# A change to a kernel

A Trainium2 kernel in raw Bass. Each change is traced through the code before it is run; then its result is given, and at the end why.

## The inputs

From the reference program:

~~~python
D_MODEL = 1024
BATCH = 1
SEQ = 1024
DEPTH = 2
GLA_HEADS = 4
GLA_DK = 64
GLA_DV = 128
GLA_GATE_RANK = 16
GLA_TAU = 16.0
GLA_CHUNK = 64
MLA_HEADS = 4
MLA_NOPE = 128
MLA_ROPE = 64
MLA_V = 128
MLA_Q_RANK = 256
MLA_KV_RANK = 128
ROPE_THETA = 10000.0
ATTN_BLOCK = 128
D_GLA = GLA_HEADS * GLA_DV
D_MLA = MLA_HEADS * MLA_V
D_MIX = D_GLA + D_MLA
D_FF = 4 * D_MODEL
N_MOD = 6
RMS_EPS = 1e-6
IN_SIZES = (GLA_HEADS * GLA_DK, GLA_HEADS * GLA_DK, D_GLA, D_GLA, GLA_GATE_RANK,
            MLA_Q_RANK, MLA_KV_RANK, MLA_ROPE)
D_IN = sum(IN_SIZES)
DEPTH_2 = 1
CHUNK = 64
EPS = 1e-6
D_MIX_2 = D_MODEL
HEAD_DIM = 64
A_WIDTH = 3 * D_MIX_2 // 8
A_HEADS = A_WIDTH // HEAD_DIM
A_BLOCK = 128
B_WIDTH = 3 * D_MIX_2 // 8
B_HEADS = B_WIDTH // HEAD_DIM
CONV_WIDTH = 4
LRU_C = 8.0
C_WIDTH = D_MIX_2 - A_WIDTH - B_WIDTH
C_GROUP_DIM = 16
C_GROUPS = C_WIDTH // C_GROUP_DIM
C_STATE = 64
OFF_A_U = 0
OFF_A_V = OFF_A_U + A_WIDTH
OFF_B_X = OFF_A_V + A_WIDTH
N_GROUPS = 4
TOP_K = 2
def setup_inputs(seed=0):
    out = dict(first_inputs(seed))
    for name, value in second_inputs(seed + 1).items():
        if name != "x":
            out[name + "_2"] = value
    return out
def setup_inputs(seed=0):
    import zlib
    import numpy as np
    out = dict(_drawn_inputs(seed))
    spreads = {}
    factors = {'gla_out_norm': 5.075,
     'q_a_norm': 8.0,
     'kv_a_norm': 7.131,
     'q_norm_nope': 8.0,
     'k_norm_nope': 8.0,
     'q_norm_rope': 8.0,
     'k_norm_rope': 8.0,
     'norm_mix_g_2': 4.18,
     'a_v_norm_g_2': 8.0,
     'a_spatial_b_2': 8.0,
     'b_conv_b_2': 4.822,
     'b_rg_b_2': 8.0,
     'b_ig_b_2': 8.0,
     'c_a_re_2': 8.0,
     'c_glu_b_2': 8.0,
     'mix_out_norm_g_2': 5.119,
     'norm_ffn_g_2': 4.619,
     'router_group_b_2': 7.712,
     'router_expert_b_2': 23.343,
     'final_norm_g_2': 8.302}
    for name, (base, spread) in spreads.items():
        noise = np.random.default_rng([zlib.crc32(name.encode()), seed]).standard_normal(out[name].shape)
        drawn = base * np.exp(spread * noise) if base else spread * noise
        out[name] = jnp.asarray(drawn.astype(out[name].dtype))
    for name, factor in factors.items():
        out[name] = (out[name] * factor).astype(out[name].dtype)
    return out
~~~

## The kernel

This version passes the check below. Parts that the changes do not touch are left out, as marked.

~~~python
import numpy as np
import concourse.bass as bass
from concourse import mybir
ALU = mybir.AluOpType
ACT = mybir.ActivationFunctionType
AX = mybir.AxisListType
F32 = mybir.dt.float32
F32R = mybir.dt.float32r
I32 = mybir.dt.int32
P = 128
S, D, DEPTH = 1024, 1024, 2
NT, KC = S // P, D // P
# ... lines 13 to 33 left out
NG, EPG = 4, 4
NE = NG * EPG
D_EXP = 512
BLOCK = 64
STEPS = -(-((1024 * 2 + NE * (BLOCK - 1)) // BLOCK) // 2)
NB = 2 * STEPS
NROWS = NB * BLOCK
LOGITS = NG + NE
# ... lines 42 to 57 left out
def constants():
# ... lines 59 to 62 left out
    for v in range(LEVELS):
        half = 2 ** v
        same = p // (2 * half) == f // (2 * half)
        c[:, K_LEVEL + v * P:K_LEVEL + (v + 1) * P] = same & (p // half % 2 == 0) & (f // half % 2 == 1)
# ... lines 67 to 80 left out
    def up(self, *key, by=1):
        self.n += by
        self.k.values[(self.name, *key)] = self.n
        return self.sem, by
    def dma(self, *key):
        return self.up(*key, by=16)
    def at(self, *key):
        if self.k.known:
            return self.sem, self.k.known[(self.name, *key)]
        return self.sem, 1
# ... lines 91 to 100 left out
    def up(self):
        return self.steps.up(self.steps.n)
# ... lines 103 to 105 left out
    def wait_ge(self, *counts):
        for sem, value in counts:
            if self.seen.get(sem.name, 0) < value:
                self.seen[sem.name] = value
                self.api.wait_ge(sem, value)
class Area:
    def __init__(self, arena, at=0):
        self.arena, self.at = arena, at
# ... lines 114 to 130 left out
def at(i, n=P):
    return slice(i * n, (i + 1) * n)
def flat(ap):
    return ap.rearrange("p a n -> p (a n)")
class Kit:
    def __init__(self, nc, dram, known):
        self.nc, self.d, self.known, self.values = nc, dram, known, {}
        self.S = Signals(self)
# ... lines 139 to 145 left out
        self.const = nc.alloc_sbuf_tensor("const", [P, K_END], F32)
        self.arena = self.memory("arena", ARENA)
        self.scratch = nc.alloc_sbuf_tensor("scratch", [P, 1024], F32)
        self.stat = nc.alloc_sbuf_tensor("stat", [P, 64], F32)
        self.pos_i = nc.alloc_sbuf_tensor("pos_i", [P, NT], I32)
        self.cond = nc.alloc_sbuf_tensor("cond", [P, KC], F32)
        self.cos = nc.alloc_sbuf_tensor("cos", [P, NT, HALF_ROPE], F32)
        self.sin = nc.alloc_sbuf_tensor("sin", [P, NT, HALF_ROPE], F32)
        self.mod = nc.alloc_sbuf_tensor("mod", [P, DEPTH, 2, 2, KC], F32)
        self.gate = nc.alloc_sbuf_tensor("gate", [P, 2, D], F32)
        self.small = nc.alloc_sbuf_tensor("small", [P, 1024], F32)
    def memory(self, name, words):
        self.starts[name] = -(-self.nc.sbuf_base // 32) * 32
        return self.nc.alloc_sbuf_tensor(name, [P, words], F32)
    def rounded(self, view):
# ... lines 161 to 165 left out
        return bass.AP(self.twins[key], 0, ((words, P), *view.ap[1:]))
    def c(self, at, n=P):
# ... lines 168 to 184 left out
def sine_angle(k, angle, shift, tmp):
# ... lines 186 to 188 left out
    c2 = float(np.float32(TWO_PI - c1))
    c3 = float(TWO_PI - c1 - c2)
# ... lines 191 to 211 left out
    nc, d, S_ = k.nc, k.d, k.S
# ... lines 213 to 215 left out
    V = k.setup = Views()
    n = NT * HALF_ROPE
    A = Area(k.arena, 0)
    V.pos, V.angle = A.take(NT), A.take(n)
    V.tmp = [[A.take(n), A.take(n)] for _ in range(2)]
    V.cond_wide = shaped(k.scratch[:, 512:512 + KC * 32], (KC, 32))
def dve_condition(k):
    nc, S_, D_ = k.nc, k.S, k.dve
# ... lines 224 to 233 left out
    nc, S_, D_, V = k.nc, k.S, k.dve, k.setup
# ... lines 235 to 244 left out
    nc, S_, A_, V = k.nc, k.S, k.act, k.setup
# ... lines 246 to 249 left out
    nc, S_, A_, V = k.nc, k.S, k.act, k.setup
# ... lines 251 to 270 left out
    V = k.ada_unit = Views()
    V.w, V.acc, V.bias = A.take(KC, P), [A.take(P) for _ in range(2)], A.take(P)
def ada_arrived(k, n):
    S_ = k.S
# ... lines 275 to 278 left out
    nc, S_, E, d = k.nc, k.S, k.sp, k.d
# ... lines 280 to 297 left out
    S_, E = k.S, k.dve
# ... lines 299 to 314 left out
    S_, E, n = k.S, k.dve, q // 2
# ... lines 316 to 330 left out
def pe_ada_sum(k, place, l, m):
    S_, E = k.S, k.pe
    i = place.pieces[m]
    acc, what = place.acc[m % 2], ada_part(i)[1]
# ... lines 335 to 337 left out
    if what == 2:
# ... lines 339 to 343 left out
def dve_ada_take(k, place, l, m):
    S_, E, v = k.S, k.dve, k.nc.vector
    i = place.pieces[m]
    part, what, n = ada_part(i)
    E.wait_ge(S_.ada_pe.at("sum", l, i))
    if what == 2:
        ins = v.tensor_copy(k.gate[:, part, at(n, PIECE)], k.ps[7])
    else:
        ins = v.tensor_scalar_add(k.mod[:, l, part, what, 4 * n:4 * n + 4], k.ps[7][:, 0:4], float(what))
# ... lines 353 to 357 left out
    nc, S_, E, V, d = k.nc, k.S, k.sp, k.ada_unit, k.d
# ... lines 359 to 362 left out
    S_, E, V = k.S, k.dve, k.ada_unit
# ... lines 364 to 373 left out
    S_, E, V = k.S, k.pe, k.ada_unit
# ... lines 375 to 383 left out
def dve_ada_unit_take(k, l, u):
    S_, E, v = k.S, k.dve, k.nc.vector
    part, what, n = ada_part(u // 4)
    first = unit_column(u)
    E.wait_ge(S_.ada_pe.at("unit", l, min(3 * (u // 3) + 2, UNITS[-1])))
    if what == 2:
        ins = v.tensor_copy(k.gate[:, part, at(4 * n + u % 4)], k.ps[7][:, first:first + P])
    else:
        c = 4 * n + u % 4
        ins = v.tensor_scalar_add(k.mod[:, l, part, what, c:c + 1], k.ps[7][:, first:first + 1], float(what))
# ... lines 394 to 401 left out
def pe_first_rows(k, m):
    S_, E, place = k.S, k.pe, k.ada[0]
# ... lines 404 to 409 left out
    ins.then_inc(*S_.ada_pe.up("rows", m))
# ... lines 411 to 422 left out
def dve_first_rows(k, m):
    S_, E, place = k.S, k.dve, k.ada[0]
    i = place.pieces[m]
    E.wait_ge(ada_bias_arrived(k, place, m).at(0, i), S_.ada_pe.at("rows", m))
# ... lines 427 to 440 left out
    V = k.mix = Views()
    ring = Area(k.weights.rearrange("p a b -> p (a b)"))
    V.kT, V.val = ring.take(MH, S), ring.take(NT, MH * MV)
    A = Area(k.arena, 8192)
    V.w_qk, V.w_am, V.w_v, V.w_o = A.take(KC, 512), A.take(KC, GR + 448), A.take(KC, 512), A.take(KC, 512)
    V.rt = A.take(2, MH + 1, HALF_ROPE)
    V.first_q = V.rt.rearrange("p a h f -> p (a h f)")[:, 0:P]
    A = Area(k.arena, 0)
    V.decay, V.ql, V.kl = A.take(LEVELS, 2, P), A.take(LEVELS, 2, P), A.take(LEVELS, 2, P)
    V.attn, V.qh, V.kn = A.take(GH, P), A.take(MH * (NOPE + ROPE)), A.take(MH * NOPE)
    V.pe_in, V.pe_rot, V.eb = A.take(MH + 1, ROPE), A.take(MH + 1, ROPE), A.take(2, P)
    A = Area(k.arena, 24576)
    V.xt, V.xn = A.take(D), A.take(D)
    V.go, V.vt, V.o, V.o_sq = (A.take(GH * DV) for _ in range(4))
    V.hT, V.wkv_up = A.take(KC, P), A.take(MH * (NOPE + MV))
    V.qk, V.ga, V.z, V.la, V.b = A.take(4, P), A.take(P), A.take(2, P), A.take(2, P), A.take(2, P)
    V.ebl, V.m_q = A.take(2, P), A.take(QR + KVR)
    V.wq_up, V.w_gate, V.qe = A.take(2, MH * (NOPE + ROPE)), A.take(GH * DK), A.take(2, P)
    V.kd, V.kdn, V.state, V.mT, V.q_out = A.take(2, P), A.take(2, P), A.take(2, 2 * DV), A.take(3, P), A.take(MH, P)
    A = Area(k.arena, 36864)
    V.kpeT, V.qpe_out = A.take(S), A.take(MH, P)
    k.kT, k.kpeT, k.val = V.kT, V.kpeT, V.val
    V.tmp = k.scratch[:, 0:MH * (NOPE + ROPE)]
    g = k.small
    V.qa_g, V.kva_g, V.qn_g, V.kn_g, V.bg, V.out_g = g[:, 0:2], g[:, 2:3], g[:, 3:4], g[:, 4:5], g[:, 5:7], g[:, 8:8 + DV]
    V.pe_g = g[:, 256:256 + (MH + 1) * ROPE].rearrange("p (h r) -> p h r", r=ROPE)
    V.q3, V.t3, V.kn3, V.o3, V.go3 = (x.rearrange("p (h n) -> p h n", h=MH) for x in (V.qh, V.tmp, V.kn, V.o, V.go))
    V.attn4 = V.attn.rearrange("p (a g) n -> p a g n", a=2)
def side(a):
# ... lines 470 to 472 left out
def before_mixer(k, E, l):
    S_ = k.S
    if l == 0:
        E.wait_ge(S_.ada_dve.at("take", 0, 3))
    else:
        E.wait_ge(S_.ff_pe.at("down", l - 1, FFC - 1, NT - 1, 1), S_.ff_dve.at("down", l - 1, FFC - 1, NT - 1, 1))
# ... lines 479 to 481 left out
    S_ = k.S
# ... lines 483 to 493 left out
    S_, row = k.S, gain_row(k)
# ... lines 495 to 498 left out
    S_, E, row, one = k.S, k.pe, gain_row(k), k.const[0:1, K_ONE:K_ONE + P]
# ... lines 500 to 505 left out
    S_, E, V, v, got = k.S, k.dve, k.mix, k.nc.vector, k.ps[7]
# ... lines 507 to 515 left out
    S_, V, d = k.S, k.mix, k.d
# ... lines 517 to 528 left out
    nc, S_, V, d = k.nc, k.S, k.mix, k.d
# ... lines 530 to 532 left out
def sp_mixer_weights(k, l):
    nc, S_, E, V, d = k.nc, k.S, k.sp, k.mix, k.d
# ... lines 535 to 543 left out
    if l > 0:
        E.wait_ge(S_.ff_pe.at("down", l - 1, FFC - 2, NT - 1, 1))
    nc.sync.dma_start(V.wkv_up, d["w_kv_up"][l]).then_inc(*S_.kv_up_in.dma(l))
def sp_first_x(k, l):
    nc, S_, E, V = k.nc, k.S, k.sp, k.mix
# ... lines 549 to 552 left out
    nc, S_, E, V = k.nc, k.S, k.sp, k.mix
# ... lines 554 to 558 left out
    nc, S_, E, V, d = k.nc, k.S, k.sp, k.mix, k.d
# ... lines 560 to 571 left out
    nc, S_, E, V, st = k.nc, k.S, k.pool, k.mix, k.stat
# ... lines 573 to 593 left out
    S_, E, V = k.S, k.pe, k.mix
# ... lines 595 to 602 left out
    S_, E, V = k.S, k.pe, k.mix
# ... lines 604 to 613 left out
    S_, E, V = k.S, k.pe, k.mix
# ... lines 615 to 622 left out
    S_, E, V = k.S, k.pe, k.mix
# ... lines 624 to 633 left out
    S_, E, V = k.S, k.pe, k.mix
# ... lines 635 to 640 left out
    V = k.mix
    k.mm(k.ps[5], [(V.hT[:, c, :], V.w_o[:, c, :]) for c in range(GATE_FIRST, KC)], start=False).then_inc(*k.S.mix_pe.up("go", l, t))
def pe_level(k, l, t, lv):
    S_, E, V = k.S, k.pe, k.mix
# ... lines 645 to 663 left out
    V = k.mix
    k.mm(k.ps[4][:, 0:448], [(V.hT[:, c, :], V.w_am[:, c, GR:GR + 448]) for c in range(KC)]).then_inc(*k.S.mix_pe.up("m", l, t))
def pe_mixer(k, l):
    S_, E, V, ps = k.S, k.pe, k.mix, k.ps
    out, made, read = S_.mix_pe, S_.mix_act, S_.mix_dve
    if l > 0:
        E.wait_ge(S_.ff_dve.at("down", l - 1, FFC - 1, NT - 1, 1))
# ... lines 671 to 773 left out
    S_, E, V = k.S, k.act, k.mix
# ... lines 775 to 777 left out
    k.nc.scalar.activation(V.xn, V.xt, ACT.Square, accum_out=k.stat[:, 0:1]).then_inc(*S_.mix_act.up("sq_x", l, t))
# ... lines 779 to 781 left out
    S_, E, V = k.S, k.act, k.mix
# ... lines 783 to 791 left out
    S_, E, V = k.S, k.act, k.mix
# ... lines 793 to 797 left out
    S_, E, V = k.S, k.act, k.mix
# ... lines 799 to 804 left out
def act_mixer(k, l):
    nc, S_, E, V, d, st = k.nc, k.S, k.act, k.mix, k.d, k.stat
# ... lines 807 to 814 left out
    for t in range(NT):
# ... lines 816 to 821 left out
        s.activation(V.la, V.la, ACT.Exp, scale=-1.0).then_inc(*E.up())
# ... lines 823 to 826 left out
        s.activation(V.go, k.ps[5], ACT.Exp, scale=-1.0).then_inc(*E.up())
        go = E.last
        E.wait_ge(inverse)
        s.activation(V.la, V.la, ACT.Ln, bias=1.0).then_inc(*out.up("ln", l, t))
        E.wait_ge(go)
        s.activation(V.go, V.go, ACT.Ln, bias=1.0).then_inc(*E.up())
# ... lines 833 to 844 left out
        s.activation(V.go, V.go, ACT.Exp, scale=-1.0).then_inc(*out.up("go", l, t))
# ... lines 846 to 885 left out
        r = side(t // (NT // 2))
# ... lines 887 to 898 left out
    S_, E, V = k.S, k.dve, k.mix
# ... lines 900 to 902 left out
    S_, E, V = k.S, k.dve, k.mix
# ... lines 904 to 910 left out
def dve_level(k, l, t, lv):
    S_, E, V = k.S, k.dve, k.mix
    out = S_.mix_dve
    E.wait_ge(S_.mix_pe.at("level", l, t, lv), out.at("level", l, t, lv - 1) if lv else out.at("diag", l, t))
    mask = spread(k.c(K_LEVEL + lv * P).unsqueeze(1).unsqueeze(1), P, 2, 2, P).bitcast(I32)
# ... lines 916 to 918 left out
    nc, S_, E, V, st = k.nc, k.S, k.dve, k.mix, k.stat
# ... lines 920 to 1035 left out
def attention_views(k):
    V = k.att = Views()
    A = Area(k.arena, 8192)
    V.qT, V.qpeT = [A.take(S) for _ in range(2)], [A.take(S) for _ in range(2)]
    V.prob = [A.take(S) for _ in range(2)]
    V.probT = [A.take(NT, P) for _ in range(2)]
    V.out = [A.take(MV) for _ in range(2)]
    V.scale = float((NOPE + ROPE) ** -0.5)
# ... lines 1044 to 1059 left out
    S_ = k.S
# ... lines 1061 to 1064 left out
def sp_first_queries(k, l):
    nc, S_, E, V, d = k.nc, k.S, k.sp, k.att, k.d
# ... lines 1067 to 1069 left out
    nc.sync.dma_start(V.qpeT[0][side(1), 512:n], d["qpe_all"][0][:, 512:n]).then_inc(*queries_arrived(k, 0).dma())
    nc.sync.dma_start(V.qpeT[0][side(0), 0:n], d["qpe_all"][0][:, 0:n]).then_inc(*queries_arrived(k, 0).dma(l, 0))
def sp_queries(k, l, h):
    nc, V, d = k.nc, k.att, k.d
    nc.sync.dma_start(V.qT[h % 2], d["q_all"][h]).then_inc(*queries_arrived(k, h).dma())
    nc.sync.dma_start(V.qpeT[h % 2][side(1), 512:], d["qpe_all"][h][:, 512:]).then_inc(*queries_arrived(k, h).dma())
    nc.sync.dma_start(V.qpeT[h % 2][side(0)], d["qpe_all"][h]).then_inc(*queries_arrived(k, h).dma(l, h))
def sp_attention(k, l):
    nc, S_, E, V, d = k.nc, k.S, k.sp, k.att, k.d
    place, O = k.ada_att[l], k.outs
# ... lines 1080 to 1110 left out
def pe_scores(k, l, n):
    S_, E, V = k.S, k.pe, k.att
# ... lines 1113 to 1125 left out
    for a, cols in enumerate(parts):
        i = k.mm(sc[:, cols], [(V.qpeT[h % 2][side(a), at(qt)], k.kpeT[side(a), cols])], start=False)
    i.then_inc(*S_.att_pe.up("scores", l, n))
def pe_prob_turn(k, l, n):
    S_, E, V = k.S, k.pe, k.att
# ... lines 1131 to 1141 left out
    S_, E, V = k.S, k.pe, k.att
# ... lines 1143 to 1165 left out
    S_, E, V = k.S, k.dve, k.att
# ... lines 1167 to 1179 left out
    S_, E, V = k.S, k.dve, k.att
# ... lines 1181 to 1199 left out
    S_, E, V = k.S, k.act, k.att
# ... lines 1201 to 1210 left out
    S_, E, V = k.S, k.act, k.att
# ... lines 1212 to 1217 left out
    S_, E, V = k.S, k.act, k.att
# ... lines 1219 to 1233 left out
    A, V = Area(k.arena), Views()
    k.outs = V
    V.x, V.hT, hi = A.take(NT, D), A.take(KC, S), A.take(KC, S)
    V.h_hi, V.h_lo = k.rounded(hi), k.rounded(V.hT)
    V.w = A.take(KC, D)
    A.skip(KC * 256)
    V.xn, V.tmp, V.mixed = A.take(D), A.take(D), A.take(D)
# ... lines 1241 to 1468 left out
def ff_views(k):
# ... lines 1470 to 1476 left out
    up, down = A.take(KC * 256), A.take(2 * D)
    V.up_hi, V.down_hi = k.rounded(shaped(up, (KC, 256))), [k.rounded(shaped(w, (2, D))) for w in (down, up)]
# ... lines 1479 to 1501 left out
def ff_bank_read(k, l, u):
    up, n, j = ff_use(u - 7)
    return k.S.ff_act.at("relu", l, n, j) if up else k.S.ff_dve.at("down", l, n, j // 2, j % 2)
# ... lines 1505 to 1512 left out
def sp_down(k, l, n):
    wd = k.d["w_mlp_down"][l].rearrange("(c k p) n -> c p k n", p=P, k=2)
    k.nc.sync.dma_start(k.ff.down_w[down_slot(n)], wd[n]).then_inc(*ff_arrived(k, down_slot(n)).dma("down", l, n))
# ... lines 1516 to 1519 left out
def sp_ff(k, l):
# ... lines 1521 to 1524 left out
    for n in range(2, FFC + 1):
# ... lines 1526 to 1534 left out
        else:
            E.wait_ge(S_.ff_pe.at("down", l, m - 2, NT - 1, 1))
# ... lines 1537 to 1544 left out
    for t in range(NT):
        E.wait_ge(S_.ff_dve.at("down", l, FFC - 1, t, 1))
# ... lines 1547 to 1563 left out
def act_down_high(k, l, n):
# ... lines 1565 to 1568 left out
    elif n > 0:
        E.wait_ge(S_.ff_pe.at("down", l, n - 1, NT - 1, 1))
    k.nc.scalar.activation(down_high(k, n), V.down_w[down_slot(n)], ACT.Copy).then_inc(*S_.ff_act.up("down_hi", l, n))
def act_ff(k, l):
# ... lines 1573 to 1576 left out
    for n in range(FFC + 1):
        if n > 1:
            act_down_high(k, l, n - 1)
        if n < FFC:
            b = n % 2
            for j in range(4):
# ... lines 1583 to 1586 left out
                if n >= 2:
                    E.wait_ge(pe.at("down", l, n - 2, NT - 1, 1))
# ... lines 1589 to 1609 left out
def dve_down_weights(k, l, n):
    S_, E, V = k.S, k.dve, k.ff
    v, w = k.nc.vector, V.down_w[down_slot(n)]
    E.wait_ge(ff_arrived(k, down_slot(n)).at("down", l, n))
# ... lines 1614 to 1616 left out
def dve_ff(k, l):
# ... lines 1618 to 1621 left out
    for n in range(FFC + 1):
# ... lines 1623 to 1631 left out
        if n > 0:
            m = n - 1
            for j in range(16):
                t, half = j // 2, j % 2
                xs = V.x[:, t, at(half, 512)]
                E.wait_ge(pe.at("down", l, m, t, half))
                if m > 0:
                    E.wait_ge(out.at("down", l, m - 1, t, half))
                v.tensor_tensor(xs, xs, ff_bank(k, down_use(m) + j), ALU.add).then_inc(*out.up("down", l, m, t, half))
# ... lines 1641 to 1667 left out
def pe_down(k, l, n):
# ... lines 1669 to 1671 left out
    for j in range(16):
        t, half, u = j // 2, j % 2, down_use(n) + j
        tok, cols = at(t), at(half, 512)
        if u >= 7:
            E.wait_ge(ff_bank_read(k, l, u))
        i = k.split_mm(ff_bank(k, u), [(V.u_hi[b][:, c, tok], V.u_lo[b][:, c, tok], down_hi[:, c, cols], V.down_lo[slot][:, c, cols]) for c in range(2)])
        i.then_inc(*S_.ff_pe.up("down", l, n, t, half))
# ... lines 1679 to 1689 left out
def second_views(k):
# ... lines 1691 to 1693 left out
    V.w_a, V.ws, V.vg, V.rows = A.take(KC, 2 * AW), A.take(AH, P), A.take(AW), A.take(P)
# ... lines 1695 to 1747 left out
    V.multi, V.upto, V.again, V.less = A.take(NE, NT), A.take(NE, NT), A.take(NE, NT), A.take(P)
# ... lines 1749 to 1751 left out
    V.hot = k.small[:, 256:256 + NT * 2 * NE].rearrange("p (t a e) -> p t a e", t=NT, a=2)
    V.gate = k.small[:, 544:544 + 2 * NT].rearrange("p (t a) -> p t a", a=2)
LAST = DEPTH - 1
def ff_done(k):
    return k.S.ff_dve.at("down", LAST, FFC - 1, NT - 1, 1)
# ... lines 1757 to 1762 left out
def sp_second_ahead(k):
# ... lines 1764 to 1767 left out
    for src, n, _ in V.pieces:
        s.dma_start(V.rows[row:row + n], src).then_inc(*S_.cols_in.dma())
# ... lines 1770 to 1773 left out
    E.wait_ge(S_.ff_pe.at("down", LAST, FFC - 2, NT - 1, 1))
    for g in (3, 0, 1):
        sp_feature_weights(k, g)
def sp_gating(k):
    k.sp.wait_ge(k.S.ff_pe.at("down", LAST, FFC - 1, NT - 1, 1), ff_done(k))
# ... lines 1779 to 1787 left out
def pe_gat_features(k, t):
    S_, E, V = k.S, k.pe, k.gat
    E.wait_ge(S_.gat_dve.at("h", t, 1))
    for n, what in enumerate("uv"):
        E.wait_ge(S_.gat_act.at(what, t - 1) if t > 0 else S_.gat_dve.at("wsT"))
        k.mm(k.ps[2 + n][:, 0:AW], [(k.hT2[:, c, at(t)], V.w_a[:, c, at(n, AW)]) for c in range(KC)]).then_inc(*S_.gat_pe.up(what, t))
# ... lines 1794 to 1806 left out
def pe_gating(k):
    S_, E, V = k.S, k.pe, k.gat
    E.wait_ge(ff_done(k), S_.cols_in.at())
    k.turn([(k.ps[5][:, 0:V.n_rows], V.rows[0:V.n_rows])]).then_inc(*S_.gat_pe.up("cols"))
# ... lines 1811 to 1824 left out
def act_gat_norm(k, t):
    S_, E, V = k.S, k.act, k.gat
    E.wait_ge(S_.ff_dve.at("down", LAST, FFC - 1, t, 1))
    if t >= 2:
        E.wait_ge(S_.gat_pe.at("turn", t - 2, 1))
    else:
        E.wait_ge(S_.ff_pe.at("down", LAST, FFC - 2, NT - 1, 1))
# ... lines 1832 to 2127 left out
def sp_ssm_inputs(k):
# ... lines 2129 to 2133 left out
    for a in range(2):
        r = at(a, 64)
        s.dma_start(lam[2][r], d["c_log_dt_2"][0].rearrange("(t a) -> a t", a=2)[a].partition_broadcast(64), allow_slow_non_contiguous=True).then_inc(*S_.lam_in.dma())
        for n, part in enumerate(("re", "im")):
            s.dma_start(V.B[r, n], d[f"c_b_{part}_2"][0].rearrange("(q a) p c -> a p q c", a=2)[a]).then_inc(*S_.lam_in.dma())
    for n, part in enumerate(("re", "im")):
        for h in range(2):
            src = d[f"c_c_{part}_2"][0].rearrange("(h g) c p -> h (g c) p", h=2)[h]
# ... lines 2142 to 2322 left out
def pe_ssm_in(k):
    S_, E, V = k.S, k.pe, k.ssm
    E.wait_ge(S_.ssm_dve.at("w_in", 7), S_.feat_dve.at(7, 1), S_.ssm_dve.at("mix"))
    for h in range(2):
        for r in range(2):
            for s in range(CHUNK):
                for q in range(4):
                    rows = at(q, 32)
                    i = k.nc.tensor.matmul(k.ps[q][:, at(2 * h + r)], V.w_in[rows, h, r, s, :], V.x[rows, h, s, :], start=s == 0, stop=s == CHUNK - 1)
# ... lines 2332 to 2481 left out
def sp_route(k):
# ... lines 2483 to 2492 left out
    sp_first_expert(k, "down")
# ... lines 2494 to 2548 left out
def pe_route(k):
# ... lines 2550 to 2568 left out
    k.mm(k.ps[4][:, 0:NE], [(k.c(K_ONE), V.upto[:, :, NT - 1])]).then_inc(*S_.rt_pe.up("counts"))
# ... lines 2570 to 2701 left out
    v.tensor_tensor(V.t4, val, wide(out_max, 4), ALU.is_equal).then_inc(*E.up())
    E.wait_ge(E.last)
    v.scalar_tensor_tensor(V.t4, V.t4, -64.0, iota4, ALU.mult, ALU.add).then_inc(*E.up())
    E.wait_ge(E.last)
    v.tensor_reduce(V.idx, V.t4, AX.X, ALU.min).then_inc(*E.up())
    E.wait_ge(E.last)
    v.scalar_tensor_tensor(out_hot, iota4, -64.0, wide(V.idx, 4), ALU.add, ALU.is_equal).then_inc(*E.up())
def dve_route_tables(k):
    E, v, V = k.dve, k.nc.vector, k.rt
    v.tensor_copy(V.iota4, k.c(K_IOTA, 4))
    v.tensor_scalar_add(V.less, k.c(K_BEFORE), -1.0)
    v.tensor_scalar(V.again, spread(k.c(K_IOTA, NT).unsqueeze(1), P, NE, NT), 0.5, None, ALU.is_gt)
    v.tensor_reduce(V.fold, k.ident().rearrange("p (g b) -> p b g", g=4), AX.X, ALU.add).then_inc(*E.up())
def dve_route(k):
    S_, E, V = k.S, k.dve, k.rt
    v = k.nc.vector
    before_route(k, E)
    dve_rt_norms(k, 0)
    dve_rt_residual(k, 0)
    dve_rt_norms(k, 1)
    dve_rt_norm(k, 0)
    for t in range(NT - 2):
        dve_rt_residual(k, t + 1)
        dve_rt_norms(k, t + 2)
        dve_rt_logits(k, t)
        dve_rt_norm(k, t + 1)
        if t == 2:
            dve_route_tables(k)
    for half in range(2):
        dve_rt_residual(k, NT - 1, range(3 * half, 3 * half + 3))
        dve_last_weighted(k, half)
    dve_rt_logits(k, NT - 2)
    dve_last_logits(k)
    gl = V.lg[:, :, 0:NG]
    E.wait_ge(S_.rt_dve.at("logits", NT - 1))
    dve_first_max(k, gl, V.g_max, V.g_hot)
    E.wait_ge(E.last)
    v.tensor_tensor(V.ge, V.lg[:, :, NG:].rearrange("p t (g e) -> p t g e", g=NG), spread(V.g_hot.unsqueeze(3), P, NT, NG, EPG), ALU.mult).then_inc(*E.up())
    E.wait_ge(E.last)
    v.tensor_reduce(V.el, V.ge.rearrange("p t g e -> p t e g"), AX.X, ALU.add).then_inc(*E.up())
    dve_first_max(k, V.el, V.m1, V.e_hot1)
    E.wait_ge(E.last)
    v.scalar_tensor_tensor(V.el, V.e_hot1, -3.0e38, V.el, ALU.mult, ALU.add).then_inc(*E.up())
    dve_first_max(k, V.el, V.m2, V.e_hot2)
    E.wait_ge(E.last)
    for n, e_hot in enumerate((V.e_hot1, V.e_hot2)):
        v.tensor_tensor(V.hot[:, :, n, :].rearrange("p t (g e) -> p t g e", g=NG), spread(V.g_hot.unsqueeze(3), P, NT, NG, EPG),
                        spread(e_hot.unsqueeze(2), P, NT, NG, EPG), ALU.mult).then_inc(*E.up())
    E.wait_ge(E.last)
    v.tensor_tensor(V.multi.rearrange("p e t -> p t e"), V.hot[:, :, 0, :], V.hot[:, :, 1, :], ALU.add).then_inc(*E.up())
    E.wait_ge(E.last)
    v.tensor_tensor_scan(flat(V.upto), flat(V.again), flat(V.multi), 0.0, ALU.mult, ALU.add).then_inc(*S_.rt_dve.up("upto"))
    v.tensor_tensor(V.g_exp, gl, wide(V.g_max, 4), ALU.subtract).then_inc(*S_.rt_dve.up("g_diff"))
    v.tensor_tensor(V.ex, V.m2, V.m1, ALU.subtract).then_inc(*S_.rt_dve.up("e_diff"))
def dve_route_gates(k):
    S_, E, V = k.S, k.dve, k.rt
    v = k.nc.vector
    E.wait_ge(S_.rt_act.at("e_exp"))
    v.tensor_reduce(V.g_sum, V.g_exp, AX.X, ALU.add).then_inc(*E.up())
    v.tensor_scalar_add(V.den, V.ex, 1.0).then_inc(*E.up())
    E.wait_ge(E.last)
    v.tensor_tensor(V.den, V.den, V.g_sum, ALU.mult).then_inc(*E.up())
    E.wait_ge(E.last)
    v.reciprocal(V.den, V.den).then_inc(*E.up())
    E.wait_ge(E.last)
    v.tensor_copy(V.gate[:, :, 0], V.den).then_inc(*E.up())
    v.tensor_tensor(V.gate[:, :, 1], V.den, V.ex, ALU.mult).then_inc(*E.up())
HALF_ROWS = STEPS * BLOCK
def place_views(k):
    V = k.place = Views()
    A = Area(k.arena, 34304)
    V.row_hot, V.blk_hot = A.take(NT, 2, P), A.take(NT, 2, P // 4)
    V.pad, V.end, V.start = A.take(NE), A.take(NE), A.take(NE)
    V.first, V.big, V.blk = A.take(NE, NT), A.take(NT, 2, NE), A.take(NB, NE)
    V.parts = V.first.rearrange("p e t -> p (e t)")
    V.be, V.same, V.be2 = A.take(NB), A.take(NB), V.big.rearrange("p t a e -> p (t a e)")[:, 0:2 * NB].rearrange("p (h n) -> p h n", h=2)
    V.dest, V.in_blk, V.in_row, V.side = A.take(NT, 2), A.take(NT, 2), A.take(NT, 2), A.take(NT, 2)
    V.last, V.row_gate, V.tok_less = A.take(NT, 2), A.take(STEPS), A.take(NT)
    V.token, V.found, V.spare = V.be, V.same, A.take(1)
    V.to_rows, V.to_tokens = k.gate[:, 1, :], k.gate[:, 0, :]
# ... lines 2782 to 2788 stand in the diff
    here = slice(4 * half, 4 * half + 4)
    n = NT
    all_of = lambda ap: ap[:, here].rearrange("p t a n -> p (t a) n")
    k.nc.vector.tensor_tensor(all_of(V.row_hot), spread(k.c(K_IOTA, P).unsqueeze(1), P, n, P),
                              spread(V.in_row[:, here].rearrange("p t a -> p (t a)").unsqueeze(2), P, n, P), ALU.is_equal).then_inc(*k.S.place_dve.up("row", half))
def dve_placement(k):
    S_, E, V, R = k.S, k.dve, k.place, k.rt
    v = k.nc.vector
    E.wait_ge(S_.rt_pe.at("counts"))
    v.tensor_scalar_add(V.tok_less, k.c(K_TOK, NT), -NO_TOKEN).then_inc(*E.up())
    v.tensor_scalar(V.pad, k.ps[4][:, 0:NE], 1.0 / BLOCK, (BLOCK - 1) / BLOCK - 0.5 + 0.5 / BLOCK, ALU.mult, ALU.add).then_inc(*E.up())
    E.wait_ge(E.last)
    v.tensor_scalar_add(V.pad, V.pad, MAGIC).then_inc(*E.up())
    E.wait_ge(E.last)
    v.tensor_scalar(V.pad, V.pad, -MAGIC, float(BLOCK), ALU.add, ALU.mult).then_inc(*E.up())
    E.wait_ge(E.last)
    v.tensor_tensor_scan(V.end, k.c(K_ONE, NE), V.pad, 0.0, ALU.mult, ALU.add).then_inc(*E.up())
    E.wait_ge(E.last)
    v.tensor_tensor(V.start, V.end, V.pad, ALU.subtract).then_inc(*E.up())
    E.wait_ge(E.last, S_.rt_pe.at("before"))
    v.tensor_tensor(V.first, k.ps[6][:, 0:P].rearrange("p (e t) -> p e t", t=NT), spread(V.start.unsqueeze(2), P, NE, NT), ALU.add).then_inc(*E.up())
    E.wait_ge(E.last)
    v.tensor_tensor(V.big, R.hot, spread(V.first.rearrange("p e t -> p t e").unsqueeze(2), P, NT, 2, NE), ALU.mult).then_inc(*E.up())
    E.wait_ge(E.last)
    v.tensor_reduce(V.dest, V.big, AX.X, ALU.add).then_inc(*E.up())
    E.wait_ge(E.last)
    v.tensor_scalar(V.side, V.dest, float(HALF_ROWS), None, ALU.is_ge).then_inc(*E.up())
    E.wait_ge(E.last)
    v.scalar_tensor_tensor(V.dest, V.side, -float(HALF_ROWS), V.dest, ALU.mult, ALU.add).then_inc(*E.up())
    E.wait_ge(E.last)
    v.tensor_scalar(V.in_blk, V.dest, 1.0 / BLOCK, 0.5 / BLOCK - 0.5, ALU.mult, ALU.add).then_inc(*E.up())
    E.wait_ge(E.last)
    v.tensor_scalar_add(V.in_blk, V.in_blk, MAGIC).then_inc(*E.up())
    E.wait_ge(E.last)
    v.tensor_scalar_add(V.in_blk, V.in_blk, -MAGIC).then_inc(*E.up())
    E.wait_ge(E.last)
    v.scalar_tensor_tensor(V.in_row, V.in_blk, -float(BLOCK), V.dest, ALU.mult, ALU.add).then_inc(*E.up())
    E.wait_ge(E.last)
    v.scalar_tensor_tensor(V.in_row, V.side, float(BLOCK), V.in_row, ALU.mult, ALU.add).then_inc(*E.up())
    n = P // 4
    v.tensor_tensor(V.blk_hot.rearrange("p t a n -> p (t a) n"), spread(k.c(K_IOTA, n).unsqueeze(1), P, 2 * NT, n),
                    spread(V.in_blk.rearrange("p t a -> p (t a)").unsqueeze(2), P, 2 * NT, n), ALU.is_equal).then_inc(*E.up())
    E.wait_ge(E.last)
    v.tensor_tensor(V.blk_hot, V.blk_hot, spread(V.tok_less.unsqueeze(2).unsqueeze(3), P, NT, 2, n), ALU.mult).then_inc(*S_.place_dve.up("blk"))
    dve_row_hot(k, 0)
    dve_row_hot(k, 1)
    v.tensor_scalar_mul(V.be, k.c(K_IOTA, NB), float(BLOCK)).then_inc(*E.up())
    E.wait_ge(E.last)
    v.tensor_tensor(V.blk, spread(V.end.unsqueeze(1), P, NB, NE), spread(V.be.unsqueeze(2), P, NB, NE), ALU.is_le).then_inc(*E.up())
    compared = E.last
    E.wait_ge(S_.place_pe.at("parts"))
    v.tensor_copy(V.parts, k.ps[7][:, 0:P]).then_inc(*S_.place_dve.up("parts"))
    E.wait_ge(compared)
    v.tensor_reduce(V.be, V.blk, AX.X, ALU.add).then_inc(*E.up())
    count = E.last
    E.wait_ge(S_.place_pe.at("tok"))
    v.tensor_scalar(V.row_i[:], k.ps[5][:, 0:STEPS], NO_TOKEN, 1023.0, ALU.add, ALU.min).then_inc(*S_.place_dve.up("tok"))
    E.wait_ge(count)
    v.tensor_scalar_min(V.be, V.be, float(NE - 1)).then_inc(*E.up())
    E.wait_ge(E.last)
    v.tensor_scalar(V.same[:, 0:1], V.be[:, 0:1], 0.0, None, ALU.is_equal)
    v.tensor_tensor(V.same[:, 1:], V.be[:, 1:], V.be[:, 0:NB - 1], ALU.is_equal).then_inc(*E.up())
    E.wait_ge(E.last)
# ... lines 2852 to 2863 stand in the diff
    dve_route_gates(k)
    dve_gate_rows(k)
def dve_sum_rows(k):
    S_, E, V = k.S, k.dve, k.place
    v = k.nc.vector
    token, found, spare = V.token[0:BLOCK], V.found[0:BLOCK], V.spare[0:BLOCK]
    E.wait_ge(S_.place_dve.at("token"))
    v.tensor_scalar_add(V.spare, k.c(K_TOK + NT - 1, 1), float(P))
    v.tensor_scalar(found, token, -0.5, None, ALU.is_lt).then_inc(*E.up())
    E.wait_ge(E.last)
    v.tensor_scalar(token, token, NO_TOKEN, spare, ALU.add, ALU.subtract).then_inc(*E.up())
    E.wait_ge(E.last)
    v.tensor_tensor(token, token, found, ALU.mult).then_inc(*E.up())
    E.wait_ge(E.last)
    v.tensor_scalar(V.sum_i[0:BLOCK].rearrange("p c s -> p (c s)"), token, spare, None, ALU.add).then_inc(*S_.place_dve.up("sum rows"))
def dve_gate_rows(k):
    S_, E, V, gate = k.S, k.dve, k.place, k.rt.gate
    v, n = k.nc.vector, P // 4
    E.wait_ge(S_.place_pe.at("parts"))
    v.tensor_tensor(V.blk_hot.rearrange("p t a n -> p (t a) n"), spread(k.c(K_IOTA, n).unsqueeze(1), P, 2 * NT, n),
                    spread(V.in_blk.rearrange("p t a -> p (t a)").unsqueeze(2), P, 2 * NT, n), ALU.is_equal).then_inc(*E.up())
    E.wait_ge(E.last)
    v.tensor_tensor(V.blk_hot, V.blk_hot, spread(gate.unsqueeze(3), P, NT, 2, n), ALU.mult).then_inc(*S_.place_dve.up("gate blk"))
def pe_gate_parts(k):
    S_, E, V = k.S, k.pe, k.place
    E.wait_ge(S_.place_dve.at("gate blk"), S_.place_dve.at("parts"))
    for half in range(2):
        for n in range(2):
            for g in range(4):
                t = 4 * half + g
                i = k.nc.tensor.matmul(k.ps[7][32 * g:32 * g + 32, 0:P], V.blk_hot[:, t, n, :], V.row_hot[:, t, n, :],
                                       start=half == 0 and n == 0, stop=half == 1 and n == 1)
    i.then_inc(*S_.place_pe.up("gate parts"))
def pe_gate_rows(k):
    S_, E, V = k.S, k.pe, k.place
    E.wait_ge(S_.place_dve.at("gate parts"))
    k.mm(k.ps[7][:, P:P + STEPS], [(V.parts, k.rt.fold[:, 0:STEPS])]).then_inc(*S_.place_pe.up("row gate"))
def dve_gate_parts(k):
    S_, E, V = k.S, k.dve, k.place
    E.wait_ge(S_.place_pe.at("gate parts"), S_.place_pe.at("tok"))
    k.nc.vector.tensor_copy(V.parts, k.ps[7][:, 0:P]).then_inc(*S_.place_dve.up("gate parts"))
def dve_row_gates(k):
    S_, E, V = k.S, k.dve, k.place
    E.wait_ge(S_.place_pe.at("row gate"))
    k.nc.vector.tensor_copy(V.row_gate, k.ps[7][:, P:P + STEPS]).then_inc(*S_.place_dve.up("row gate"))
def dve_last_rows(k):
    S_, E, V = k.S, k.dve, k.place
    v = k.nc.vector
    v.tensor_scalar(V.last, V.in_blk, STEPS - 1.5, None, ALU.is_gt).then_inc(*E.up())
    E.wait_ge(E.last)
    for t in range(NT):
        i = v.tensor_scalar(V.to_rows[:, at(t)], V.row_hot[:, t, 0, :], V.last[:, t, 0:1], None, ALU.mult)
    i.then_inc(*E.up())
    E.wait_ge(E.last)
    for t in range(NT):
        i = v.scalar_tensor_tensor(V.to_rows[:, at(t)], V.row_hot[:, t, 1, :], V.last[:, t, 1:2], V.to_rows[:, at(t)], ALU.mult, ALU.add)
    i.then_inc(*S_.place_dve.up("last rows"))
def pe_last_rows(k, half):
    S_, E, V = k.S, k.pe, k.place
    E.wait_ge(S_.place_dve.at("last rows") if half == 0 else S_.ex_dve.at("to tokens", 0))
    k.turn4(k.ps[7], V.to_rows, half).then_inc(*S_.ex_pe.up("last rows", half))
def dve_last_turned(k, half):
    S_, E, V = k.S, k.dve, k.place
    E.wait_ge(S_.ex_pe.at("last rows", half))
    k.nc.vector.tensor_copy(V.to_tokens[:, at(half, 512)], k.ps[7]).then_inc(*S_.ex_dve.up("to tokens", half))
def pe_placement(k):
    S_, E, V = k.S, k.pe, k.place
    E.wait_ge(S_.place_dve.at("blk"), S_.rt_dve.at("logits", NT - 1))
    for half in range(2):
        E.wait_ge(S_.place_dve.at("row", half))
        for n in range(2):
            for g in range(4):
                t = 4 * half + g
                i = k.nc.tensor.matmul(k.ps[7][32 * g:32 * g + 32, 0:P], V.blk_hot[:, t, n, :], V.row_hot[:, t, n, :],
                                       start=half == 0 and n == 0, stop=half == 1 and n == 1)
    i.then_inc(*S_.place_pe.up("parts"))
    E.wait_ge(S_.place_dve.at("parts"), S_.rt_act.at("turned", NT - 1, 1))
    k.mm(k.ps[5][:, 0:STEPS], [(V.parts, k.rt.fold[:, 0:STEPS])]).then_inc(*S_.place_pe.up("tok"))
    for c in range(2):
        i = k.mm(k.ps[6][0:BLOCK, at(c, STEPS)], [(V.parts[:, at(c, BLOCK)], k.rt.fold[:, 0:STEPS])])
    i.then_inc(*S_.place_pe.up("side tok"))
def expert_views(k):
    V = k.ex = Views()
    n = KC * D_EXP
    A = Area(k.arena, 18432 + NT * D)
    ring = k.weights.rearrange("p a b -> p (a b)")
    V.w = {"gate": [k.arena[:, (2 + c) * n:(3 + c) * n] for c in range(2)], "up": [ring[:, c * n:(c + 1) * n] for c in range(2)],
           "down": [k.arena[:, c * n:(c + 1) * n] for c in range(2)]}
    V.xg = [A.take(D) for _ in range(2)]
    V.x = [A.take(KC, P) for _ in range(2)]
    V.sg, V.su = [A.take(D_EXP) for _ in range(2)], A.take(D_EXP)
    V.h = A.take(4, P)
    V.ys = [A.take(D) for _ in range(2)]
def rows_arrived(k, s):
# ... lines 2958 to 2966 stand in the diff
        E.wait_ge(S_.ex_pe.at("turn", s - 2, 1))
    nc.gpsimd.indirect_dma_start(out=V.xg[s % 2], out_offset=None, in_=k.d["hn"],
                                 in_offset=bass.IndirectOffsetOnAxis(ap=k.place.row_i[:, s:s + 1], axis=0)).then_inc(*rows_arrived(k, s).dma(s))
def first_arrived(k, what):
    return {"gate": k.S.eg_first, "up": k.S.eu_first, "down": k.S.ed_first}[what]
def sp_first_expert(k, what):
# ... lines 2973 to 2990 stand in the diff
    S_, E, V = k.S, k.pool, k.ex
    E.wait_ge(S_.ex_act.at("ys", s))
    if c == 1:
        E.wait_ge(scattered(k, 0).at(s))
    elif s > 0:
        E.wait_ge(scattered(k, 1).at(s - 1))
    else:
        E.wait_ge(S_.place_dve.at("sum rows"), S_.sums_out.at(NT - 1))
    k.nc.gpsimd.indirect_dma_start(out=k.d["sums"], out_offset=bass.IndirectOffsetOnAxis(ap=k.place.sum_i[0:BLOCK, c, s:s + 1], axis=0),
                                   in_=V.ys[s % 2][at(c, BLOCK)], in_offset=None, compute_op=ALU.add).then_inc(*scattered(k, c).dma(s))
def pool_experts(k):
    S_, E = k.S, k.pool
# ... lines 3003 to 3033 stand in the diff
    rows = V.xg[s % 2].rearrange("p (n c) -> p c n", c=KC)
    for half in range(2):
        if s > 0:
            E.wait_ge(S_.ex_act.at("x", s - 1, half))
        k.turn([(k.ps[half][:, at(j)], rows[:, 4 * half + j, :]) for j in range(4)]).then_inc(*S_.ex_pe.up("turn", s, half))
def pe_pair(k, what, s, bank, left, blocks, a=0):
    w = [shaped(k.ex.w[what][c], (4, D) if what == "down" else (KC, D_EXP)) for c in range(2)]
    n = w[0].shape[1]
    for b in blocks:
        for c in range(2):
            i = k.nc.tensor.matmul(bank[at(c, BLOCK), :], left[:, b, at(c, BLOCK)], w[c][:, b, at(a, 512)], start=b == 0, stop=b == n - 1)
    return i
# ... lines 3046 to 3052 stand in the diff
def pe_experts(k):
    S_, E, V = k.S, k.pe, k.ex
    pe_rows(k, 0)
    E.wait_ge(S_.ex_act.at("x", 0, 1))
    for h in range(2):
        pe_kind(k, "gate", 0, V.x[0], [k.ps[3]], h)
    for s in range(STEPS):
        m = (s + 1) % 2
        if s + 1 < STEPS:
            pe_rows(k, s + 1)
        if s > 0:
            E.wait_ge(S_.ex_dve.at("su", s - 1))
        for h in range(2):
            pe_kind(k, "up", s, V.x[s % 2], [k.ps[2]], h)
        if s + 1 < STEPS:
            E.wait_ge(S_.ex_act.at("x", s + 1, 1), S_.ex_act.at("silu", s))
            pe_kind(k, "gate", s + 1, V.x[m], [k.ps[3]], 0)
        if s == 0:
            pe_gate_parts(k)
        E.wait_ge(S_.ex_dve.at("su", s))
        if s > 0:
            E.wait_ge(S_.ex_dve.at("h", s - 1))
        hidden = V.su.rearrange("p (n c) -> p c n", c=4)
        k.turn([(k.ps[4][:, at(j)], hidden[:, j, :]) for j in range(4)]).then_inc(*S_.ex_pe.up("hidden", s))
        if s == 0:
            pe_gate_rows(k)
        if s + 1 < STEPS:
            pe_kind(k, "gate", s + 1, V.x[m], [k.ps[3]], 1)
        if s in (1, 2):
            pe_last_rows(k, s - 1)
        E.wait_ge(S_.ex_dve.at("h", s))
        if s > 0:
            E.wait_ge(S_.ex_act.at("ys", s - 1))
        if s < STEPS - 1:
            for h in range(2):
                pe_kind(k, "down", s, V.h, [k.ps[5], k.ps[6]], h)
# ... lines 3089 to 3095 stand in the diff
def pe_last_combine(k):
    S_, E, V = k.S, k.pe, k.place
    E.wait_ge(S_.ex_dve.at("to tokens", 1), S_.ex_act.at("x", STEPS - 1, 1), S_.ex_dve.at("su", STEPS - 1), S_.ex_dve.at("h", STEPS - 1))
    for u in range(2 * NT):
        t, half = u // 2, u % 2
        E.wait_ge(S_.ex_act.at("last ys", half))
        if u >= len(LAST_BANKS):
            E.wait_ge(S_.comb_dve.at("part", u - len(LAST_BANKS)))
        k.mm(k.ps[LAST_BANKS[u % len(LAST_BANKS)]], [(V.to_tokens[:, at(t)], k.ex.ys[(STEPS - 1) % 2][:, at(half, 512)])]).then_inc(*S_.comb_pe.up(u))
def act_rows(k, s):
    S_, E, V = k.S, k.act, k.ex
    for half in range(2):
        E.wait_ge(S_.ex_pe.at("turn", s, half))
        if s >= 2:
            E.wait_ge(S_.ex_pe.at("up", s - 2, 1))
        k.nc.scalar.activation(flat(V.x[s % 2][:, 4 * half:4 * half + 4, :]), k.ps[half], ACT.Copy).then_inc(*S_.ex_act.up("x", s, half))
def act_silu(k, s):
    S_, E, V = k.S, k.act, k.ex
    E.wait_ge(S_.ex_pe.at("gate", s, 1))
    if s >= 2:
        E.wait_ge(S_.ex_dve.at("su", s - 2))
    k.nc.scalar.activation(V.sg[s % 2], k.ps[3], ACT.Silu).then_inc(*S_.ex_act.up("silu", s))
def act_store(k, s):
    S_, E, V = k.S, k.act, k.ex
    E.wait_ge(S_.ex_pe.at("down", s, 1))
    if s >= 2:
        E.wait_ge(ys_stored(k, s - 2).at(s - 2))
    if s < 2:
        E.wait_ge(S_.place_dve.at("row gate") if s == 0 else S_.place_dve.at("last rows"))
    k.nc.scalar.activation(V.ys[s % 2], pair(k, 5).rearrange("p a n -> p (a n)"), ACT.Copy, scale=k.place.row_gate[:, s:s + 1]).then_inc(*S_.ex_act.up("ys", s))
def act_experts(k):
    k.nc.scalar.dma_start(k.scratch[:], k.d["final_norm_g_2"].partition_broadcast(P)).then_inc(*k.S.final_in.dma())
    act_rows(k, 0)
    act_silu(k, 0)
    for s in range(STEPS):
        if s + 1 < STEPS:
            act_rows(k, s + 1)
        if s > 0:
            act_store(k, s - 1)
        if s + 1 < STEPS:
            act_silu(k, s + 1)
    act_last_store(k)
def act_last_store(k):
    S_, E, V, s = k.S, k.act, k.ex, STEPS - 1
    E.wait_ge(ys_stored(k, s - 2).at(s - 2))
    for a in range(2):
        E.wait_ge(S_.ex_pe.at("down", s, a))
        k.nc.scalar.activation(V.ys[s % 2][:, at(a, 512)], k.ps[5 + a], ACT.Copy, scale=k.place.row_gate[:, s:s + 1]).then_inc(*S_.ex_act.up("last ys", a))
def dve_experts(k):
    S_, E, V = k.S, k.dve, k.ex
    v = k.nc.vector
    for s in range(STEPS):
        E.wait_ge(S_.ex_pe.at("up", s, 1), S_.ex_act.at("silu", s))
        if s > 0:
            E.wait_ge(S_.ex_pe.at("hidden", s - 1))
        v.tensor_tensor(V.su, V.sg[s % 2], k.ps[2], ALU.mult).then_inc(*S_.ex_dve.up("su", s))
        if s == 0:
            dve_gate_parts(k)
        E.wait_ge(S_.ex_pe.at("hidden", s))
        if s > 0:
            E.wait_ge(S_.ex_pe.at("down", s - 1, 1))
        v.tensor_copy(flat(V.h), k.ps[4]).then_inc(*S_.ex_dve.up("h", s))
        if s == 0:
            dve_row_gates(k)
            dve_last_rows(k)
        if s in (1, 2):
            dve_last_turned(k, s - 1)
def sp_experts(k):
    S_, E = k.S, k.sp
    E.wait_ge(scattered(k, 1).at(STEPS - 2))
    for t in range(NT):
        k.nc.sync.dma_start(k.x2[:, t, :], k.d["sums"][at(t), :]).then_inc(*token_rows(k, t).dma())
def combine_views(k):
    V = k.comb = Views()
    V.junk, V.gain = Area(k.arena, 0).take(D), k.scratch[:]
def token_rows(k, t):
    S_ = k.S
    return (S_.y_in0, S_.y_in1, S_.y_in2, S_.y_in3, S_.y_in4, S_.y_in5, S_.y_in6, S_.y_in7)[t]
def pool_combine(k):
    S_, E, st = k.S, k.pool, k.stat
# ... lines 3176 to 3178 left out
def act_combine(k):
    S_, E, V, st = k.S, k.act, k.comb, k.stat
    E.wait_ge(S_.ex_pe.at("down", STEPS - 1, 1))
# ... lines 3182 to 3310 left out
def _declare(nc, arrays, mybir_):
    d = {n: nc.dram_tensor(f"in_{n}", a.shape, mybir_.dt.from_np(a.dtype), kind="ExternalInput").ap() for n, a in arrays.items()}
    for n, shape in _SCRATCH.items():
        kind = I32 if n in INT_SCRATCH else F32
# ... lines 3315 to 3330 left out
~~~

## The check

Each version is built for the chip and then run in the instruction-level simulator with its race detector on. The run must end, and the outputs must be finite and agree with the reference within bounds. A version can fail by a data race, a semaphore race, a deadlock, NaN or inf, wrong values, a read of memory that it has not written, or a refusal by the build. The simulator fills memory that was never written with NaN and refuses most reads of bytes that still belong to an earlier tile.

## Change 1, to the kernel above

~~~diff
--- before.py
+++ after.py
@@ -2782,7 +2782,7 @@
     assert A.at <= 38300, A.at
     nc = k.nc
     V.sum_i = nc.alloc_sbuf_tensor("sum_i", [P, 2, STEPS], I32)
-    V.be_i = nc.alloc_sbuf_tensor("be_i", [P, 2, NB], I32)
+    V.be_i = nc.alloc_sbuf_tensor("be_i", [P, NB], I32)
     V.row_i = nc.alloc_sbuf_tensor("row_i", [P, STEPS], I32)
 def dve_row_hot(k, half):
     V = k.place
@@ -2852,12 +2852,9 @@
     v.memset(V.same[:, STEPS:STEPS + 1], 0.0)
     v.tensor_scalar(V.be, V.be, float(P), k.c(K_TOK, 1), ALU.mult, ALU.add).then_inc(*E.up())
     E.wait_ge(E.last)
-    v.scalar_tensor_tensor(V.be, V.same, float(2 * NE * P), V.be, ALU.mult, ALU.add).then_inc(*E.up())
-    E.wait_ge(E.last)
-    for h in range(2):
-        v.tensor_scalar(V.be2[:, h, :], V.be, 2.0, float(h), ALU.mult, ALU.add).then_inc(*E.up())
-    E.wait_ge(E.last)
-    v.tensor_copy(V.be_i[:], V.be2).then_inc(*S_.place_dve.up("be"))
+    v.scalar_tensor_tensor(V.be, V.same, float(NE * P), V.be, ALU.mult, ALU.add).then_inc(*E.up())
+    E.wait_ge(E.last)
+    v.tensor_copy(V.be_i[:], V.be).then_inc(*S_.place_dve.up("be"))
     E.wait_ge(S_.place_pe.at("side tok"))
     v.tensor_copy(V.token[0:BLOCK], k.ps[6][0:BLOCK, 0:2 * STEPS]).then_inc(*S_.place_dve.up("token"))
     dve_sum_rows(k)
@@ -2958,9 +2955,8 @@
     return k.S.rows_in0 if s % 2 == 0 else k.S.rows_in1
 def ys_stored(k, s):
     return scattered(k, 1)
-def arrived(k, what, h):
-    S_ = k.S
-    return {"gate": (S_.eg_in0, S_.eg_in1), "up": (S_.eu_in0, S_.eu_in1), "down": (S_.ed_in0, S_.ed_in1)}[what][h]
+def arrived(k, what):
+    return {"gate": k.S.eg_in, "up": k.S.eu_in, "down": k.S.ed_in}[what]
 def pool_gather(k, s):
     nc, S_, E, V = k.nc, k.S, k.pool, k.ex
     if s >= 2:
@@ -2973,18 +2969,17 @@
     k.nc.sync.dma_start(k.ex.w[what][0], k.d[f"expert_w_{what}_2"][0][0].rearrange("(p k) n -> p (k n)", p=P)).then_inc(*first_arrived(k, what).dma())
 def sides(s):
     return (1, 0) if s == 0 else (0, 1)
-def pool_load(k, what, s, h):
+def pool_load(k, what, s):
     nc, S_, E, V = k.nc, k.S, k.pool, k.ex
     if s > 0:
-        E.wait_ge(S_.ex_pe.at(what, s - 1, h))
+        E.wait_ge(S_.ex_pe.at(what, s - 1, 1))
     else:
         E.wait_ge(first_arrived(k, what).at())
-    rows = k.d[f"expert_w_{what}_2"][0].rearrange("e (p h k) n -> (e p h) (k n)", p=P, h=2)
-    n = KC * D_EXP // 2
+    rows = k.d[f"expert_w_{what}_2"][0].rearrange("e (p k) n -> (e p) (k n)", p=P)
     for c in sides(s):
         b = c * STEPS + s
-        nc.gpsimd.indirect_dma_start(out=V.w[what][c][:, at(h, n)], out_offset=None, in_=rows, in_offset=bass.IndirectOffsetOnAxis(ap=k.place.be_i[:, h, b:b + 1], axis=0),
-                                     bounds_check=2 * NE * P - 1, oob_is_err=False).then_inc(*arrived(k, what, h).dma(s, c))
+        nc.gpsimd.indirect_dma_start(out=V.w[what][c], out_offset=None, in_=rows, in_offset=bass.IndirectOffsetOnAxis(ap=k.place.be_i[:, b:b + 1], axis=0),
+                                     bounds_check=NE * P - 1, oob_is_err=False).then_inc(*arrived(k, what).dma(s, c))
 def scattered(k, c):
     return k.S.rows_out0 if c == 0 else k.S.rows_out1
 def pool_scatter(k, s, c):
@@ -3003,31 +2998,24 @@
     E.wait_ge(S_.place_dve.at("tok"), S_.hn_out.at(NT - 1))
     pool_gather(k, 0)
     E.wait_ge(S_.place_dve.at("be"))
-    pool_load(k, "gate", 0, 0)
-    pool_load(k, "gate", 0, 1)
+    pool_load(k, "gate", 0)
     pool_gather(k, 1)
-    pool_load(k, "up", 0, 0)
-    pool_load(k, "up", 0, 1)
-    pool_load(k, "down", 0, 0)
-    pool_load(k, "down", 0, 1)
-    pool_load(k, "gate", 1, 0)
-    pool_load(k, "gate", 1, 1)
+    pool_load(k, "up", 0)
+    pool_load(k, "down", 0)
+    pool_load(k, "gate", 1)
     for s in range(STEPS):
         if s + 2 < STEPS:
             pool_gather(k, s + 2)
         if s > 0:
             pool_scatter(k, s - 1, 0)
         if s + 1 < STEPS:
-            pool_load(k, "up", s + 1, 0)
-            pool_load(k, "up", s + 1, 1)
+            pool_load(k, "up", s + 1)
         if s > 0:
             pool_scatter(k, s - 1, 1)
         if s + 2 < STEPS:
-            pool_load(k, "gate", s + 2, 0)
-            pool_load(k, "gate", s + 2, 1)
+            pool_load(k, "gate", s + 2)
         if s + 1 < STEPS:
-            pool_load(k, "down", s + 1, 0)
-            pool_load(k, "down", s + 1, 1)
+            pool_load(k, "down", s + 1)
 def pe_rows(k, s):
     S_, E, V = k.S, k.pe, k.ex
     E.wait_ge(rows_arrived(k, s).at(s))
@@ -3046,7 +3034,7 @@
 def pe_kind(k, what, s, left, banks, h):
     S_, E = k.S, k.pe
     n = (4 if what == "down" else KC) // 2
-    E.wait_ge(arrived(k, what, h).at(s, sides(s)[1]))
+    E.wait_ge(arrived(k, what).at(s, sides(s)[1]))
     for a, bank in enumerate(banks):
         i = pe_pair(k, what, s, bank, left, range(h * n, (h + 1) * n), a)
     i.then_inc(*S_.ex_pe.up(what, s, h))
@@ -3089,7 +3077,7 @@
     pe_last_down(k)
 def pe_last_down(k):
     S_, E, V, s = k.S, k.pe, k.ex, STEPS - 1
-    E.wait_ge(arrived(k, "down", 0).at(s, sides(s)[1]), arrived(k, "down", 1).at(s, sides(s)[1]))
+    E.wait_ge(arrived(k, "down").at(s, sides(s)[1]))
     for a in range(2):
         pe_pair(k, "down", s, k.ps[5 + a], V.h, range(4), a).then_inc(*S_.ex_pe.up("down", s, a))
 LAST_BANKS = (0, 1, 2, 3, 4, 7)
~~~

### Trace

1. The diff, in order.
 - `V.be_i` shrinks from [P, 2, NB] to [P, NB] I32.
 - `dve_placement`: the repeat offset changes from `2 * NE * P` to `NE * P`. The two `be2` ops and their wait go. `V.be_i` is copied straight from `V.be`.
 - `arrived`: six semaphores become `eg_in`, `eu_in`, `ed_in`.
 - `pool_load`: there is one gather per side over all of `V.w[what][c]`, with row view `(e p) (k n)`, bound `NE * P - 1`, and a wait on `ex_pe.at(what, s - 1, 1)`.
 - `pool_experts`: each pair of half loads becomes one call.
 - `pe_kind` and `pe_last_down` wait on the merged semaphore.

2. Sizes. NE = 16. STEPS = ceil(((2048 + 16*63) // 64) / 2) = ceil(47 / 2) = 24, so NB = 48. `be_i` is 48 int32 per partition instead of 96, so space falls. The copy source `V.be` is `A.take(NB)`, [P, 48] F32, which matches `V.be_i[:]`. This is a VectorE F32-to-I32 SBUF copy, as before.

3. Do the new indices name the same bytes? For gate, an expert is 1024 x 512 with k = 8, so row e*128 + p holds matrix rows 8p..8p+7: 4096 words. The old view split those rows into h = 0, 1 at row 2*(e*128+p)+h, landing at `at(h, 2048)`. The two halves joined are the new row. For down, 512 x 1024 gives k = 4, again 4096 words. `V.w[what][c]` is n = KC * D_EXP = 4096 words wide. `sp_first_expert` uses `(p k) n -> p (k n)`, so a skipped first load leaves the same layout. Values agree.

4. Does the skip still work? `V.be` becomes expert * 128 + p, at most 15*128 + 127 = 2047, which is the bound. With `V.same` = 1, 2048 is added, so the smallest is 2048 > 2047. `oob_is_err=False` then leaves the slot alone, as intended for a repeated expert. The first block of side 1 has `V.same[:, STEPS:STEPS + 1]` zeroed, so it loads. All integers are small and exact in fp32.

5. Do the semaphore counts hold? At s = 0 `sides` gives (1, 0): `eg_in` takes 16 for c = 1 and 16 for c = 0. The wait key is (0, sides(0)[1]) = (0, 0), value 32. At s = 1 the keys are (1, 0) = 48 and (1, 1) = 64, and the wait is 64. At s = 23 the wait is 32*24 = 768. Two DMAs share the semaphore, but each wait asks for the sum of both.

 Could a later load's increments fill an earlier wait? The load for s + 1 starts after `ex_pe.at(what, s, 1)`, and the h = 1 matmuls followed the full wait for s. No increment of s + 1 can therefore precede it. The Trainium skill's DMA page warns that partial completions of a second DMA can fill the first one's count; here only the full sum is waited for. The second `pe_kind` wait, h = 1, is suppressed by `seen`, and h = 0 already required the whole load.

6. Can a load overwrite weights still being read? The old h = 0 load waited on h = 0 matmuls. The new whole load waits on the h = 1 increment, which is later in the PE stream. The Trainium skill's TensorE page states that matmuls start and complete in program order, so h = 0 reads are covered. For down, `up(what, s, h)` exists at every s up to 22. The last load, s = 23, waits on (down, 22, 1). `pe_last_down` waits for 768 on `ed_in`, covering both sides.

7. Does the later start of the half-0 load make a cycle? Pool runs gather 0, gate 0, gather 1, up 0, down 0, gate 1. Gate 1 waits on (gate, 0, 1), which PE issues before its loop, needing x0 and gate 0 only. At s = 0 up 1 waits on (up, 0, 1), and PE needs rows 1 and up 0, both issued. Gate 2 waits on (gate, 1, 1), which follows the `hidden` turn of s = 0 and needs gate 1 and `su` 0. Down 1 waits on (down, 0, 1), with down 0 loaded.

 Middle trip s = 10: scatter 9 waits on `ys` 9, stored after x 11, whose gather was issued at s = 9. Up 11 waits on (up, 10, 1), gate 12 on (gate, 11, 1), and down 11 on (down, 10, 1); every needed load was issued earlier. At s = 22 only up 23 and down 23 are issued, and at s = 23 none. The old h = 1 call already made each of these waits at the same place in Pool's order, so Pool's order gains no new wait.

8. The removed wait. `be2` used to separate `V.be` from the copy. Now `v.tensor_copy(V.be_i[:], V.be)` reads `V.be`, and the next VectorE op writes `V.token[0:BLOCK]`, where `V.token` is `V.be`; 2 * STEPS = 48 covers the same columns on partitions 0..63. Between them stands only `E.wait_ge(S_.place_pe.at("side tok"))`. That increment needs `parts` and `rt_act`, not `be`, so no semaphore orders the read before the write.

 Is that a race? Both are on VectorE, and the direction is write after read. The Trainium skill calls VectorE's queue strict FIFO, and its Vector page shows the next op issuing after the last input is consumed and the pipe empties. Its warning concerns read after write. It adds that an op that is not held starts earlier, so some risk remains. The copy streams 48 elements and began first; the writer would have to overtake its reads. Whether the detector counts this pair is not shown.

9. Do other users of `V.be` or the old names remain? `dve_sum_rows` works on `V.token` after waiting for `token`. `V.found` is `V.same`, last read by the offset op, and a wait follows that. `V.be2` stays defined and unused. Pool reads `be_i` after `place_dve.at("be")`, attached to the copy. The lines that declare semaphore names are left out.

10. Weighing. Layout, bounds, counts and Pool order all close. The riskiest new access is the `token` write over `V.be` just after the copy reads it, closed by VectorE's in-order issue in `v.tensor_copy(V.token[0:BLOCK], ...)` rather than by a semaphore. The forecast is a pass, with a data race there as the main alternative.

Verdict before the run: it passes the check (chance of passing: 73 in 100).

### Result

The version failed with a data race.

~~~text
RaceCondition: Single-core race (core 0)
WRITE(arena) without proper synchronization with prior op READ(arena) which is DVE instruction #3125, but this WRITE is only synchronized with DVE instructions through #3124.
Prior Instruction I-25167 : DVE TensorCopy wait:S[dve_step]>=616 out=[dt.int32@be_i_set:[[48, 128], [1, 48]]] in=[dt.float32@arena_set+38064:[[38400, 128], [1, 48]]]  update:S[place_dve]++1
Current Instruction I-25169 : DVE TensorCopy wait:S[place_pe]>=3 out=[dt.float32@arena_set+38064:[[38400, 64], [1, 48]]] in=[dt.float32@psum_set+3072:[[4096, 64], [1, 48]]]  update:S[place_dve]++1
~~~

## Trying a fix

Step 8 found it: DVE instruction #3125 (I-25167) is the `be_i` copy reading `V.be` at arena+38064, and I-25169 is the `V.token` write there, synchronized only through #3124. Its `place_pe` wait (>=3) must be joined by one on `place_dve` `"be"`.

~~~diff
--- before.py
+++ after.py
@@ -2856,5 +2856,5 @@
     E.wait_ge(E.last)
     v.tensor_copy(V.be_i[:], V.be).then_inc(*S_.place_dve.up("be"))
-    E.wait_ge(S_.place_pe.at("side tok"))
+    E.wait_ge(S_.place_dve.at("be"), S_.place_pe.at("side tok"))
     v.tensor_copy(V.token[0:BLOCK], k.ps[6][0:BLOCK, 0:2 * STEPS]).then_inc(*S_.place_dve.up("token"))
     dve_sum_rows(k)
~~~

The copy's own increment now completes before the token write may start, so the read of `V.be` is ordered before it. The increment comes earlier on the same engine, so no cycle can form, and no count or space total changes. The remaining risk is a fault this early stop hid, most likely in the merged load semaphores `eg_in`, `eu_in` and `ed_in`; their waits ask for full sums, so a pass is expected. Chance of passing: 90 in 100.

The patched version passed the check.

The run confirms the added wait on `place_dve` `"be"`: the race is gone, and no fault in the merged load semaphores showed behind it. It does not show what a chip would do, since the patched version was not run on one. The patch cures the fault and keeps the whole change. It gives up only the chance for the `V.token` write to start while the `be_i` copy is still running.

## Why change 1 failed

The rule behind the message: a VectorE write to bytes that an earlier VectorE op reads must be ordered after that read by a semaphore wait or an explicit drain, and program order does not count. Before the change, the copy read `V.be2`, which lies in `V.big`. The last readers of `V.be` were the two `be2` ops, and the `E.wait_ge(E.last)` after them ordered the later write.

Whether a chip would be harmed is unclear: the Trainium skill's measured stale cases are reads after writes, and its held() conditions appear not to hold this write.

The trace in hindsight. Step 8 found the exact pair and said that "no semaphore orders the read before the write". It then leaned on "The Trainium skill calls VectorE's queue strict FIFO" and on the pipe emptying between ops. Step 10 repeated this as the closing line.

The assumption was that in-order issue orders a read against the next write. The same Vector page calls the DRAIN a start-to-start gap, not a data-visibility fence, and says an op that is not held starts earlier. Step 8 noted only the second point. It also left open whether the checker counts the pair, although a race had been listed as a failure.

Two printed facts pointed to a race: the alias `V.token` = `V.be`, and the wait that went with the `be2` ops. The repair is one more count in an existing wait. The counts in steps 2, 4 and 5 (48 blocks, row 2047, 768 on `ed_in`) hold, and the patched version passed with them unchanged.

To carry over. When a change adds or moves a VectorE read of a buffer, or removes a wait after one, list every alias of that buffer and check that some semaphore wait or explicit drain orders the read before the next write to the same bytes, even when that write is also on VectorE. VectorE's in-order issue does not satisfy this checker.
